# A change to a kernel

A Trainium2 kernel in raw Bass. Each change is traced through the code before it is run; then its result is given, and at the end why.

## The inputs

From the reference program:

~~~python
D_MODEL = 1024
BATCH = 1
SEQ = 512
DEPTH = 1
MEM_LEN = 256
A_HEADS = 8
A_HEAD_DIM = 64
A_WIDTH = A_HEADS * A_HEAD_DIM
MOBA_BLOCK = 256
MOBA_TOPK = 3
Q_BLOCK = 128
G_HEADS = 4
G_WIDTH = D_MODEL - A_WIDTH
G_HEAD_V = G_WIDTH // G_HEADS
G_KEY_WIDTH = G_WIDTH // 2
G_HEAD_K = G_KEY_WIDTH // G_HEADS
G_GATE_RANK = 16
G_GATE_NORM = 16.0
G_CHUNK = 64
MIX_WIDTH = A_WIDTH + G_WIDTH
IN_SPLITS = (A_WIDTH, A_WIDTH, A_WIDTH, G_KEY_WIDTH, G_KEY_WIDTH, G_WIDTH, G_GATE_RANK, G_WIDTH)
IN_COLS = 3 * A_WIDTH + 2 * G_KEY_WIDTH + G_WIDTH + G_GATE_RANK + G_WIDTH
X_HEADS = 4
X_HEAD_DIM = D_MODEL // X_HEADS
D_FF = 4 * D_MODEL
RP_BUCKETS = 32
RP_MAX_DIST = 128
EPS = 1e-6
GMLP_WIDTH = 512
GMLP_GROUPS = 4
GMLP_GROUP_DIM = GMLP_WIDTH // GMLP_GROUPS
CHUNK = 128
ATTN_PATTERNS = ((128, 1), (512, 4), (2048, 16))
N_ATTN_GROUPS = len(ATTN_PATTERNS)
HEADS_PER_GROUP = 4
HEAD_DIM = 128
ATTN_GROUP_WIDTH = HEADS_PER_GROUP * HEAD_DIM
ROPE_DIM = HEAD_DIM // 4
def setup_inputs(seed=0):
    out = dict(first_inputs(seed))
    for name, value in second_inputs(seed + 1).items():
        if name != "x":
            out[name + "_2"] = value
    return out
def setup_inputs(seed=0):
    import zlib
    import numpy as np
    out = dict(_drawn_inputs(seed))
    spreads = {}
    factors = {'norm_xattn': 8.0,
     'norm_mem': 6.001,
     'b_gate_2': 8.0,
     'ln_v_bias_2': 5.854,
     'norm_mlp': 3.855}
    for name, (base, spread) in spreads.items():
        noise = np.random.default_rng([zlib.crc32(name.encode()), seed]).standard_normal(out[name].shape)
        drawn = base * np.exp(spread * noise) if base else spread * noise
        out[name] = __import__('jax').numpy.asarray(drawn.astype(out[name].dtype))
    for name, factor in factors.items():
        out[name] = (out[name] * factor).astype(out[name].dtype)
    return out
~~~

## The kernel

This version passes the check below. Parts that the changes do not touch are left out, as marked.

~~~python
import math
from contextlib import ExitStack
from itertools import chain
import numpy as np
import concourse.bass as bass
from concourse import mybir
F32 = mybir.dt.float32
F32R = mybir.dt.float32r
I32 = mybir.dt.int32
ACT = mybir.ActivationFunctionType
ALU = mybir.AluOpType
AX = mybir.AxisListType
P = 128
T = 512
TT = T // P
D = 1024
KC = D // P
M = 256
# ... lines 19 to 25 left out
B_HEADS, B_DIM = 4, 128
PATTERNS = 3
RADIUS = 64
ROPE_DIM = 32
# ... lines 30 to 74 left out
INTO = ("q1", (0, 0), "q6", "q5", "q7", (0, 1), (1, 0))
# ... lines 76 to 83 left out
        self.kind, self.banks, self.fill = kind, banks, fill
        self.n, self.h, self.p = n, h, p
        self.out, self.major, self.src, self.dst = out, major, src, dst
        self.rows, self.half, self.bank, self.blk, self.mid = rows, half, bank, blk, mid
        self.first, self.splits = first, splits
        self.ready, self.qk_ready, self.after = ready, qk_ready, after
        self.tiles, self.gains, self.chunks, self.row, self.row_n = tiles, gains, chunks, row, row_n
        self.of = of
# ... lines 92 to 95 left out
        self.part, self.sum_a, self.sq = part, sum_a, sq
        self.nth, self.halved, self.mode, self.made = nth, halved, mode, made
# ... lines 98 to 101 left out
class Schedule:
# ... lines 103 to 109 left out
        self.mine, self.coming = [], [self.unit(("first", t)) for t in range(4)]
# ... lines 111 to 127 left out
    def add(self, kind, banks=(), counts=(), **more):
        fields = dict(more)
        for name, n in dict(counts).items():
            fields[name] = self.count(name, n)
        st = Step(kind, list(banks), [self.fill(b) for b in banks], **fields)
        (self.items if self.body is None else self.body).append(st)
        return st
# ... lines 135 to 177 left out
        elif kind in UNITS:
# ... lines 179 to 182 left out
        self.before = (list(self.fills), dict(self.counts), self.group, self.n_units, self.n_raw, self.n_down)
# ... lines 184 to 195 left out
        more = self.turns - 1
# ... lines 197 to 213 left out
        for _ in self.bank_steps(*args, **more):
            pass
    def bank_steps(self, out, major, src, rows=KC, banks=4, halves=1, ready=None, blk=0, mid=None, dst=None, p=None,
             after=None, fused=False, pairs=False, by_tile=False, halved=None, of=None, in_parts=False, banks_at=None):
        g, together = self.group, []
        self.group += 1
        self.mine = self.coming
# ... lines 221 to 281 left out
        for _ in steps:
# ... lines 283 to 285 left out
    def products(self, dst, first=False):
        g = self.group
        self.group += 1
        self.mine = self.coming
# ... lines 290 to 293 left out
        place = {u.slot: j for j, u in enumerate(self.mine)}
        ends = []
        squared = self.count("sq", 0)
        sums = self.add("sums", counts={"sum_a": 4}, sq=squared, held=self.count("lo_a", 0)).sum_a
        held = self.count("lo_a", 7)
        for j in range(7):
# ... lines 300 to 302 left out
            for u in self.coming:
                after = place.get(u.slot, -1)
                if after + 1 == j:
                    splits.append(self.split_of(u, [ends[after]] if after >= 0 else [(3, self.fills_of(3))]))
            ends.append((bank + 1, self.cell(self.fills[bank + 1] + 1, ("bank", bank + 1))))
            yield self.add("product", banks, n=j, dst=dst, first=first, splits=splits,
                           units=[self.placed(self.mine[j])], held=held, of=ends, sum_a=sums, sq=squared)
        self.last_bank = 5
def at(count, turn, plus=0):
    value, growth = count
    if turn is None or growth == 0:
        return value + plus
    assert value + plus > 0
# ... lines 316 to 326 stand in the diff
    s.applied, s.scaled_at, s.rstd_at, s.gained = [None] * TT, [None] * TT, {}, {}
    s.turned, s.added = {}, {}
    def go(steps, n):
        for _ in range(n):
            next(steps, None)
    def scale_rms(src, tt, at_):
        if at_ == "evac":
            at_ = ready()
        return s.add("scale_rms", src=src, n=tt, ready=at_)
    def scale_by(src, tt):
        st = s.add("scale", counts={"rstd": 1, "xn": 1}, src=src, n=tt)
        if tt == 0:
            s.scaled = st.xn
    def scale(src, tt, at_):
        scale_rms(src, tt, at_)
        scale_by(src, tt)
    def transposed(tiles, gains, dst, src, of=None):
        chunks = [4, 5, 6, 7, 0, 1, 2, 3] if src == "mix" else list(range(KC))
        st = s.add("turn", range(KC), {"hi": KC}, tiles=tiles, gains=gains, dst=dst, src=src, chunks=chunks,
                   ready=all_out() if src == "mix" else None, of=of)
        return [(chunks.index(c), st.fill[chunks.index(c)], 1) for c in range(KC)]
    def norm(gain, dst, tiles=TT, of=None):
# ... lines 349 to 358 left out
    def moments(mode, tt, yg=None):
        st = s.add("moments", (), {"rstd": 1}, mode=mode, n=tt, yg=yg, mean=s.added["mix" if mode == "mix" else (mode, tt)])
# ... lines 361 to 364 left out
        st = s.add("apply", (), counts, mode=mode, n=tt, rstd=[s.rstd_at[mode, tt], 0],
                   made=None if from_psum else [s.gained[mode, tt], 0], ready=s.gained[mode, tt] if from_psum else None)
# ... lines 367 to 371 left out
        st = s.add("again", (), {"rstd": 1, "sq_sum": 2}, n=tt, xrows=s.applied[tt], mean=s.added["again", tt])
        s.rstd_at["again", tt] = st.rstd[0]
    def gain(tt):
        st = s.add("gain", (), {"xn": 2}, n=tt, rstd=[s.rstd_at["again", tt], 0])
# ... lines 376 to 378 left out
        st = s.add("turn2", (b, b + 1), mode=mode, n=tt, xn=s.scaled_at[tt])
# ... lines 380 to 397 left out
    def filled_by(st):
        return [(b, f, 1) for b, f in zip(st.banks, st.fill)]
    def run_mlp(dst, after_last, last):
        def up(after=None):
# ... lines 402 to 405 left out
        sums = s.count("sum_a", 4)
# ... lines 407 to 412 left out
        for _ in range(2):
# ... lines 414 to 417 left out
        up(after="fold")
        after_last()
        steps = s.bank_steps("add", "tok", "parts", rows=4, halves=2, dst=dst)
# ... lines 421 to 424 left out
        last(s.bank_steps("add", "tok", "act", rows=4, halves=2, dst=dst, by_tile=True))
# ... lines 426 to 463 left out
    def weights(p):
        turned_p.append(s.add("sa_t", SCORES, n=p, held=s.count("shares_t", 2)))
# ... lines 466 to 468 left out
        st = s.add("mem_turn", banks, {"hi": len(chunks)}, chunks=chunks, xn=s.scaled)
# ... lines 470 to 492 left out
    st = s.add("og_turn", (4, 5, 6, 7), {"hi": 4})
# ... lines 494 to 514 left out
    xo = s.ahead(s.bank_steps("add", "tok", "mid", dst="x", blk=0, in_parts=True))
# ... lines 516 to 530 left out
    tile_by_tile(s.bank_steps("add", "tok", "mid", dst="x", blk=1), lambda tt: scale("x", tt, "evac"))
# ... lines 532 to 536 left out
        for dst in ("q", "k"):
# ... lines 538 to 558 left out
        of = []
# ... lines 560 to 567 left out
        go(s.project0, 4)
    s.gemm("up", "T", "act", ready=act_ready, pairs=True)
    run_mlp("x", lambda: s.add("load2", ready=all_out()), first_end)
    go(s.project0, 16)
# ... lines 572 to 579 stand in the diff
            go(steps, 1)
            t = s.add("bt_t", t_banks, h=h, p=p, ready=filled_by(qk))
            early = p > 0 and h + 1 < B_HEADS
            if early:
# ... lines 584 to 590 stand in the diff
        s.add("stats", p=p, ready=all_out())
    attended, v_done = all_out(), ready()
    steps = s.bank_steps("u", "T", "act")
    go(steps, 1)
# ... lines 595 to 606 left out
    s.add("ybsplit", counts={"hi": 1}, ready=filled_by(ya))
    for n in range(2, 4):
        s.gemm("gate", "T", "act", blk=n)
    s.gemm("bra", "T", "mid", rows=4, halves=2, mid=0, ready=filled_by(ya))
    s.gemm("merge", "T", "mid", rows=4, halves=2, mid=1, after="yb")
    merged_ready = [(b, count, half - 1) for half in range(2) for b, count, _ in ready()]
# ... lines 613 to 619 left out
        st = next(steps)
# ... lines 621 to 636 left out
    of = []
# ... lines 638 to 654 left out
def two_blocks(nc, a, out):
    s = make_schedule()
    with ExitStack() as ctx:
# ... lines 658 to 689 left out
        ident = const("ident", [P])
        cols = const("cols", [NCOLS])
        row = const("row", [D])
# ... lines 693 to 711 left out
        band = const("band", [3 * P])
# ... lines 713 to 757 left out
        p_x = [place(f"p_x{h}", spot(n)[0], [TT, M], skip=spot(n)[1] * KB) for h, n in enumerate((0, 1, 0, 3))]
        pt_x = [place(f"pt_x{h}", spot(h)[0], [MT, T], skip=(spot(h)[1] + 8) * KB) for h in range(X_HEADS)]
        sq = place("sq", "v", [4, T])
        s1, s2, s3, s4 = (place(name, "u", [2, 2 * P], skip=2 * n * KB) for n, name in enumerate(("s1", "s2", "s3", "s4")))
# ... lines 762 to 767 left out
        top_, low_ = slice(0, 2 * P), slice(2 * P, T)
        parts = (sq[:, 0:2, top_], sq[:, 2:4, top_], s2[:], s1[:], s3[:], s4[:], sq[:, 2:4, low_])
        part_sums = (0, 0, 3, 1, 2, 4, 0)
        sums = {dst: place(f"sums_{dst}", where, [4, 2, 512]) for dst, where in (("x", "y"), ("y", "x"))}
        sums_of = {dst: {f"q{n}": sums[dst][:, k] for k, n in enumerate((1, 6, 5, 7))} for dst in "xy"}
        slot = lambda name, n, shape, skip=0: place(name, *(("y", shape, F32, 8 * KB * n + skip) if n < 2 else
                                                           ("uv"[n - 2], shape, F32, skip) if n < 4 else
# ... lines 775 to 781 stand in the diff
        pt_band, pt_own = slot("pt_band", 4, [n_band], 8 * n_band), slot("pt_own", 4, [n_own], 8 * n_own)
        pt_b = lambda st: pt_band if st.p == 0 else pt_own
        v_b = slot("v_b", 3, [TT, 4 * P])
        u_b = [slot(f"u_b{p}", (0, 5, 1)[p], [B_HEADS, T]) for p in range(PATTERNS)]
# ... lines 786 to 794 left out
        psum = ctx.enter_context(nc.psum_tensor("banks", [P, 8, 512], F32))
        bias_dram = nc.dram_tensor("bias_dram", [A_HEADS, REL], F32).ap()
        skew_dram = nc.dram_tensor("skew_dram", [A_HEADS, P, REL], F32).ap()
        stat_dram = nc.dram_tensor("stat_dram", [PATTERNS, T, B_HEADS * 2], F32).ap()
        x_dram = nc.dram_tensor("x_dram", [P, TT * D], F32).ap()
        share_dram = nc.dram_tensor("share_dram", [PATTERNS, T * B_HEADS], F32).ap()
        bank_done = [sem(f"bank_done{b}") for b in range(8)]
        bank_free = [sem(f"bank_free{b}") for b in range(8)]
# ... lines 803 to 918 left out
        def blocks_of(p):
            return BAND if p == 0 else OWN
        block = ctx.enter_context(nc.Block())
        @block.sync
        def _(sp):
            sp.dma_start(ident[:], a["ident"]).then_inc(cols_in, 16)
# ... lines 925 to 927 left out
            for t in range(4):
                sp.dma_start(w_first[:, t, :], a["weights"][t]).then_inc(first_in[t], 16)
            def load(kind, slot, tile, free, turn):
                wait(sp, lo_w, at(free, turn))
                t = at(tile, turn)
                src = a["weights"][t] if isinstance(t, int) else a["weights"][bass.ds(t, 1)].rearrange("o p w -> p (o w)")
                if kind == "raw":
                    sp.dma_start(w_raw[:, slot, :], src).then_inc(raw_in[slot], 16)
                else:
                    sp.dma_start(w_down[:, slot, :], src).then_inc(down_in[slot], 16)
# ... lines 938 to 966 left out
        def _(pe):
# ... lines 968 to 975 left out
            def begin(bank, count, turn):
                wait(pe, bank_free[bank], at(count, turn))
# ... lines 978 to 1054 left out
            def handle(st, turn):
# ... lines 1056 to 1063 left out
                elif k == "turn2":
                    src = h_tok if st.mode == "final" else y
# ... lines 1066 to 1082 left out
                elif k == "turn":
                    for n, tt in [(n, tt) for tt in range(st.tiles) for n in range(KC)]:
# ... lines 1085 to 1089 left out
                        if n == 0 and st.of in (None, "opening"):
                            pe.wait_ge(xn_made, at(st.src, turn, tt + 1))
# ... lines 1092 to 1201 left out
                elif k == "sa_t":
                    for n in range(2 * len(CAUSAL)):
# ... lines 1204 to 1207 left out
                        if n % 4 == 0:
                            begin(b, st.fill[n // 4], turn)
                        mm = pe.transpose(psum[:, b, n % 4 * P:n % 4 * P + P], p_a[(2 * st.n + head) % 4][:, block * P:block * P + P], ident[:])
                        if n % 4 == 3:
                            mm.then_inc(bank_done[b], 1)
                elif k == "sa_pv":
                    b = st.banks[0]
                    begin(b, st.fill[0], turn)
                    wait_ready(pe, st.ready, turn)
                    for i in range(TT):
                        for j in range(i + 1):
                            n = CAUSAL.index((i, j))
# ... lines 1220 to 1224 left out
                elif k == "bt_t":
                    blocks, src = blocks_of(st.p), p_b(st)
                    wait_ready(pe, st.ready, turn)
                    for n in range(len(blocks)):
# ... lines 1229 to 1235 stand in the diff
                    if st.ready is not None:
                        wait_ready(pe, st.ready, turn)
                    for n in range(2):
                        b = st.banks[n]
                        begin(b, st.fill[n], turn)
# ... lines 1241 to 1245 left out
                elif k == "ca_t":
                    pe.wait_ge(px_made, st.h + 1)
                    for mt in range(MT):
                        b = st.banks[mt]
                        begin(b, st.fill[mt], turn)
                        for tt in range(TT):
                            mm = pe.transpose(psum[:, b, tt * P:tt * P + P], p_x[st.h][:, tt, mt * P:mt * P + P], ident[:])
                        mm.then_inc(bank_done[b], 1)
                elif k == "ca_pv":
                    wait_ready(pe, st.ready, turn)
                    for e in range(2):
                        b = st.banks[e]
                        begin(b, st.fill[e], turn)
                        at_e = st.h * X_DIM + e * P
                        for mt in range(MT):
                            mm = pe.matmul(psum[:, b, :], vx[:, mt, at_e:at_e + P], pt_x[st.h][:, mt, :],
                                           start=(mt == 0), stop=(mt == MT - 1))
                        mm.then_inc(bank_done[b], 1)
                elif k == "bt_qk":
# ... lines 1265 to 1278 stand in the diff
                        begin(b, st.fill[0], turn)
                        for i in range(TT):
                            mm = pe.matmul(psum[:, b, i * P:i * P + P], q_b[:, st.h, i * P:i * P + P],
# ... lines 1282 to 1297 stand in the diff
                    for g in range(4):
                        begin(SIDE[g], st.fill[g], turn)
                        for c in range(TT):
                            mm = pe.matmul(psum[:, SIDE[g], c * P:c * P + P], vt[:, c, g * P:g * P + P], ws_t[:, g, :],
# ... lines 1302 to 1306 left out
        def _(act):
            step = [0]
            def then(ins):
                step[0] += 1
                ins.then_inc(act_step, 1)
                act.wait_ge(act_step, step[0])
            def split(st, turn):
                for n, slot, kind, raw, load, free in st.splits:
# ... lines 1315 to 1319 left out
                    elif kind in ("b11", "b21", "b22"):
                        act.wait_ge(down_in[("b11", "b12", "b21", "b22").index(kind)], at([16 * load[0], 16 * load[1]], turn, 16))
                    else:
                        act.wait_ge(sum_w, at([4 * load[0], 4 * load[1]], turn, ("t1", "t2", "t3", "t4").index(kind) + 1))
                    act.activation(w_hi[:, slot, :], landed(kind, raw), ACT.Copy).then_inc(hi_w, 1)
            def part_hi(st, j, turn):
                if part_sums[j]:
                    act.wait_ge(sum_a, at(st.sum_a, turn, part_sums[j]))
                act.activation(a_hi[:, j], parts[j], ACT.Copy).then_inc(hi_a, 1)
            def tables():
                act.preload_act_table_set("natural_log_exp_and_others")
            def rms(slot, width, signal):
                then(act.activation(lnv[:, slot], sumsq[:, slot], ACT.Ln, bias=eps[:, 0:1], scale=1.0 / width))
                act.activation(rstd[:, slot], lnv[:, slot], ACT.Exp, scale=-0.5).then_inc(signal, 1)
            def gemm(st, turn):
# ... lines 1335 to 1339 left out
                if plain is not None and plain[3]:
                    filled()
                    act.activation(plain[0], plain[1], ACT.Copy, scale=plain[2]).then_inc(bank_free[b], 1)
# ... lines 1343 to 1353 left out
                elif st.out == "up":
                    filled()
                    wait(act, lo_a, at(st.part, turn))
# ... lines 1357 to 1381 left out
                elif st.out == "merge":
                    act.wait_ge(merged, at(st.merged, turn, 1))
                    act.activation(act_hi[:, 4 * st.half + b, :], gate[st.half][:, b, :], ACT.Copy).then_inc(hi_made, 1)
            def handle(st, turn):
                k = st.kind
                if k == "start":
                    split(st, turn)
                    if st.n == 1:
                        act.wait_ge(glr_in, 16)
                        act.wait_ge(pad_made, 3)
                        act.activation(g_hi[:, :, 0:G_RANK], g_raw[:], ACT.Copy).then_inc(glr_hi, 1)
# ... lines 1393 to 1402 left out
                elif k == "whole":
                    act.wait_ge(sq_made, at(st.sq, turn))
                    act.wait_ge(lo_a, at(st.held, turn))
                    if st.dst == "parts":
                        act.activation(a_hi[:, 2], sq[:, 0:2, low_], ACT.Copy).then_inc(hi_a, 1)
                    else:
                        for c in range(4):
                            act.activation(act_hi[:, c, :], sq[:, c, :], ACT.Copy).then_inc(hi_a, 1)
# ... lines 1411 to 1416 left out
                elif k == "scale_rms":
                    src, junk = (mem, memn) if st.src == "mem" else (x, y)
# ... lines 1419 to 1431 left out
                elif k == "square":
                    tt, part = st.n, slice(512 * st.half, 512 * st.half + 512)
# ... lines 1434 to 1444 left out
                elif k == "moments":
# ... lines 1446 to 1455 left out
                    act.activation(one(rstd, 0), one(lnv, 0), ACT.Exp, scale=-0.5).then_inc(rstd_made, 1)
                elif k == "row2":
                    then(act.activation(lnv[:, 4:8], sumsq[:, 0:4], ACT.Ln, bias=eps[:, 0:1]))
                    act.activation(rstd[:, 4:8], lnv[:, 4:8], ACT.Exp, scale=-0.5).then_inc(rstd_made, 1)
                elif k == "again":
                    tt = st.n
                    halves = [sumsq[:, tt:tt + 1], sumsq[:, 12 + tt:13 + tt]]
                    for half in range(2):
                        act.wait_ge(x_rows, at(st.xrows, turn, half + 1))
                        part = slice(512 * half, 512 * half + 512)
# ... lines 1466 to 1470 left out
                    act.activation(rstd[:, 4 + tt:5 + tt], lnv[:, 4 + tt:5 + tt], ACT.Exp, scale=-0.5).then_inc(rstd_made, 1)
                elif k == "turned":
# ... lines 1473 to 1475 left out
                    act.activation(act_hi[:, 4 * g:4 * g + 4, st.n * P:st.n * P + P], psum[:, b, :].rearrange("q (c t) -> q c t", c=4),
                                   ACT.Copy).then_inc(hi_made, 1)
                elif k == "turn":
                    act.wait_ge(cols_in, 32)
                    for n_c, c in enumerate(st.chunks):
                        b, n = n_c, P * st.tiles
                        wait(act, bank_done[b], at(st.fill[n_c], turn, 1))
                        act.activation(act_hi[:, c, :], psum[:, b, 0:n], ACT.Copy, scale=col(st.gains[c], c)).then_inc(hi_made, 1)
                elif k == "gate":
# ... lines 1485 to 1492 left out
                    act.activation(ex_g[:], ex_g[:], ACT.Exp, scale=1.0 / G_NORM).then_inc(lev_exp, 1)
                elif k == "level":
                    n = st.n + 2 if st.n < len(LEVELS) else 1
                    if n < len(LEVELS):
                        act.wait_ge(lev_diff, 2 * n + 2)
                        act.activation(ex_g[:], ex_g[:], ACT.Exp, scale=1.0 / G_NORM).then_inc(lev_exp, 1)
                elif k == "farprep":
# ... lines 1500 to 1504 left out
                    act.activation(k_far[:], k_far[:], ACT.Exp, scale=1.0 / G_NORM).then_inc(far_exp, 1)
                elif k == "far":
                    for n in range(0, len(PAIRS), 2):
                        b = SIDE[n % 4]
                        act.wait_ge(bank_done[b], at(st.fill[n], turn, 1))
                        act.activation(a_far[:, n % 2, n - n % 2:n - n % 2 + 2].rearrange("q t c i -> q (t c i)"), psum[:, b, :], ACT.Copy).then_inc(bank_free[b], 1)
# ... lines 1511 to 1518 left out
                elif k == "mem_turn":
                    act.wait_ge(cols_in, 32)
                    for n, c in enumerate(st.chunks):
                        b = st.banks[n // 2]
                        act.wait_ge(bank_done[b], at(st.fill[n // 2], turn, 1))
                        act.activation(mem_hi[:, c, :], psum[:, b, n % 2 * M:n % 2 * M + M], ACT.Copy, scale=col("norm_mem", c)).then_inc(hi_made, 1)
                elif k == "og_turn":
                    for c, b in enumerate(st.banks):
                        act.wait_ge(bank_done[b], at(st.fill[c], turn, 1))
                    for c, b in enumerate(st.banks):
                        act.activation(mid_hi[1][:, c, :], psum[:, b, :], ACT.Copy, scale=col("g_norm")).then_inc(hi_made, 1)
                elif k == "sa_qk":
                    for head, i, bank, c0, upto in ((0, 3, 0, 0, 1), (1, 3, 2, 0, 2), (0, 2, 1, 0, 4), (0, 0, 1, 3 * P, 4),
# ... lines 1532 to 1534 left out
                        ins = act.activation(p_a[h % 4][:, n * P:(n + i + 1) * P], psum[:, b, c0:c0 + P * (i + 1)], ACT.Exp,
                                             bias=nmax[:, h, i:i + 1], accum_out=den[:, h, i:i + 1])
                        if i == 3 or c0 > 0:
                            ins.then_inc(bank_free[b], 1)
                elif k == "sa_t":
                    for g, b in enumerate(st.banks):
                        act.wait_ge(bank_done[b], at(st.fill[g], turn, 1))
                        act.activation(pt_a[:, 512 * g:512 * g + 512], psum[:, b, :], ACT.Copy).then_inc(bank_free[b], 1)
                elif k == "sa_pv":
                    act.wait_ge(bank_done[2], at(st.fill[0], turn, 1))
                    act.activation(mid_hi[0][:, st.n, :], psum[:, 2, :], ACT.Copy).then_inc(hi_made, 1)
                elif k == "bt_t":
                    dst = pt_b(st)
                    n = len(blocks_of(st.p))
                    for part in range(0, (n + 3) // 4, 2):
                        w, b = min(4, n - 4 * part) * P, st.banks[part]
                        act.wait_ge(bank_done[b], at(st.fill[part], turn, 1))
                        act.activation(dst[:, 4 * part * P:4 * part * P + w], psum[:, b, 0:w], ACT.Copy).then_inc(bank_free[b], 1)
                elif k == "ca_qk":
                    act.wait_ge(smax, at(st.smax, turn, 1))
                    for tt in range(TT):
                        b = st.banks[tt // 2]
                        ins = act.activation(p_x[st.h][:, tt, :], psum[:, b, tt % 2 * M:tt % 2 * M + M], ACT.Exp,
                                             bias=nmax[:, st.h, tt:tt + 1], scale=rstd[:, tt:tt + 1], accum_out=den[:, st.h, tt:tt + 1])
                        if tt % 2:
                            ins.then_inc(bank_free[b], 1)
                elif k == "ca_t":
                    b = st.banks[0]
                    act.wait_ge(bank_done[b], at(st.fill[0], turn, 1))
                    act.activation(pt_x[st.h][:, 0, :], psum[:, b, :], ACT.Copy).then_inc(bank_free[b], 1)
                elif k == "ca_pv":
                    for e in range(2):
                        b, c = st.banks[e], 2 * st.h + e
# ... lines 1568 to 1586 stand in the diff
                    act.wait_ge(joint_diff, 1)
                    act.activation(ex[:], ex[:], ACT.Exp, scale=B_DIM ** -0.5).then_inc(joint_exp, 1)
                elif k == "lnv":
                    tables()
                    act.wait_ge(vn_stats, 1)
                    then(act.activation(lnv[:, 0:TT], vmean[:, :, 1], ACT.Ln, bias=eps[:, 0:1]))
                    act.activation(rstd[:, 0:TT], lnv[:, 0:TT], ACT.Exp, scale=-0.5).then_inc(rstd_made, 1)
                elif k == "ya":
                    act.wait_ge(merged, at(st.merged, turn, 1))
                    act.activation(mid_hi[0][:, st.n, :], ya_sum[:, st.n % 2, :], ACT.Copy).then_inc(hi_made, 1)
                elif k == "ybsplit":
                    act.wait_ge(yb_sum, 1)
                    wait_ready(act, st.ready, turn)
                    act.activation(mid_hi[1][:], u_b[0][:], ACT.Copy).then_inc(hi_made, 1)
# ... lines 1601 to 1604 left out
        def _(dve):
            step = [0]
            def then(ins):
                step[0] += 1
                ins.then_inc(dve_step, 1)
                dve.wait_ge(dve_step, step[0])
# ... lines 1611 to 1615 left out
            def fold(st):
# ... lines 1617 to 1631 left out
                dve.wait_ge(fold_made, "xy".index(st.dst) + 1)
            def gemm(st, turn):
# ... lines 1634 to 1646 left out
                elif st.out == "add":
# ... lines 1648 to 1652 left out
                    part = dst[:, st.nth, col0:col0 + 512]
                    dve.tensor_tensor(part, psum[:, b, :], part, ALU.add).then_inc(bank_free[b], 1)
# ... lines 1655 to 1676 left out
            def handle(st, turn):
# ... lines 1678 to 1687 left out
                elif k == "product":
                    dst = {"x": x, "y": y}[st.dst]
                    for t, b in enumerate(st.banks):
# ... lines 1691 to 1694 left out
                        if kept:
                            part = sums_of[st.dst][INTO[st.n]][:, t, :]
                        else:
                            rows, cols = INTO[st.n]
                            part = dst[:, 2 * rows + t, 512 * cols:512 * cols + 512]
                        if st.first and (kept or st.dst == "y"):
                            dve.tensor_copy(part, psum[:, b, :]).then_inc(bank_free[b], 1)
                        else:
                            dve.tensor_tensor(part, psum[:, b, :], part, ALU.add).then_inc(bank_free[b], 1)
# ... lines 1704 to 1709 left out
                elif k == "scale":
                    src, dst = (mem, memn) if st.src == "mem" else (x, y)
                    tt = st.n
                    dve.wait_ge(rstd_made, at(st.rstd, turn, 1))
                    dve.tensor_scalar(dst[:, tt, :], src[:, tt, :], rstd[:, tt:tt + 1], None, ALU.mult).then_inc(xn_made, 1)
                elif k == "square" and st.half == 1:
                    wait_ready(dve, st.ready, turn)
                    dve.wait_ge(row_in, 16 * st.row_n)
                    src = x if st.mode == "final" else y
                    dve.tensor_tensor(gained[st.mode][:, st.n, 512:D], src[:, st.n, 512:D], row[:, 512:D], ALU.mult).then_inc(xg_last, 1)
                    dve.wait_ge(xg_last, at(st.made, turn, 1))
                elif k == "apply":
# ... lines 1722 to 1731 left out
                    elif st.mode == "mix":
                        dve.wait_ge(x_rows, TT)
                        for half in range(2):
                            part = slice(512 * half, 512 * half + 512)
# ... lines 1736 to 1738 left out
                    else:
                        dve.wait_ge(x_again, 16)
                        for half in range(2):
                            part = slice(512 * half, 512 * half + 512)
# ... lines 1743 to 1749 left out
                elif k == "gain":
# ... lines 1751 to 1753 left out
                    for half in range(2):
                        part = slice(512 * half, 512 * half + 512)
                        dve.scalar_tensor_tensor(y[:, tt, part], x[:, tt, part], rstd[:, 4 + tt:5 + tt], row3[:, part], ALU.mult, ALU.mult
                                                 ).then_inc(xn_made, 1)
                elif k == "lowered":
# ... lines 1759 to 1761 left out
                    part = (slice(None), slice(4 * g, 4 * g + 4), slice(st.n * P, st.n * P + P))
# ... lines 1763 to 1774 left out
                elif k == "gate":
                    for pair in range(2):
                        dve.wait_ge(gate_abs, pair + 1)
                        ins = dve.tensor_scalar(lev[0][:, pair, :], psum[:, 5 + pair, :], col("b_gate", pair), 0.0, ALU.add, ALU.min)
                        ins.then_inc(bank_free[5 + pair], 1)
# ... lines 1780 to 1783 left out
                    for pair in range(2):
                        for tt in range(TT):
                            part = slice(tt * P, tt * P + P)
                            ins = dve.tensor_tensor_scan(cum[:, pair, part], lev[0][:, pair, part], lev[0][:, pair, part], 0.0,
                                                         ALU.add, ALU.bypass)
                        ins.then_inc(cum_made, 1)
# ... lines 1790 to 1814 left out
                elif k == "farprep":
                    dve.wait_ge(cum_made, 2)
                    for pair in range(2):
                        for tt in range(TT):
                            part = slice(tt * P, tt * P + P)
# ... lines 1820 to 1850 left out
                elif k == "mem_turn":
                    for n, c in enumerate(st.chunks):
# ... lines 1853 to 1855 left out
                        ins = dve.scalar_tensor_tensor(mem_lo[:, c, :], psum[:, b, n % 2 * M:n % 2 * M + M], col("norm_mem", c), mem_hi[:, c, :],
                                                       ALU.mult, ALU.subtract)
                        if n % 2 == 1:
                            ins.then_inc(bank_free[b], 1)
# ... lines 1860 to 1864 left out
                elif k == "sa_qk":
                    if st.n == 0:
                        dve.wait_ge(near_in, 16)
                    for head, i, bank, c0 in ((0, 3, 0, 0), (1, 3, 2, 0), (0, 2, 1, 0), (0, 0, 1, 3 * P), (1, 2, 3, 0), (1, 0, 3, 3 * P)):
# ... lines 1869 to 1872 left out
                        dve.tensor_reduce(nmax[:, h, i:i + 1], psum[:, b, c0:end], AX.X, ALU.max, negate=True).then_inc(smax, 1)
                    b, both = st.banks[4], slice(2 * st.n, 2 * st.n + 2)
                    dve.wait_ge(bank_done[b], at(st.fill[4], turn, 1))
                    pair = psum[:, b, :].rearrange("q (h k) -> q h k", h=2)
                    then(dve.tensor_tensor(pair, pair, near[:, both, :], ALU.add))
                    dve.tensor_reduce(nmax[:, both, 1], pair, AX.X, ALU.max, negate=True).then_inc(smax, 1)
                elif k == "sa_scale":
                    both = slice(2 * st.n, 2 * st.n + 2)
                    wait_ready(dve, st.ready, turn)
                    then(dve.reciprocal(rden[:, both, :], den[:, both, :]))
                    for h in (2 * st.n, 2 * st.n + 1):
                        for i in range(TT):
                            n = CAUSAL.index((i, 0))
                            part = p_a[h % 4][:, n * P:(n + i + 1) * P]
                            ins = dve.tensor_scalar(part, part, rden[:, h, i:i + 1], None, ALU.mult)
                        ins.then_inc(shares_made, 1)
                elif k == "sa_pv":
                    dve.wait_ge(hi_made, at(st.hi, turn, 1))
                    dve.tensor_tensor(mid_lo[0][:, st.n, :], psum[:, 2, :], mid_hi[0][:, st.n, :], ALU.subtract).then_inc(bank_free[2], 1)
                elif k == "bt_t":
                    dst = pt_b(st)
# ... lines 1894 to 1900 stand in the diff
                    b = st.banks[0]
                    dve.tensor_reduce(nmax[:, st.h, :], psum[:, b:b + 2, :].rearrange("q b (t m) -> q (b t) m", t=2), AX.X, ALU.max,
                                      negate=True).then_inc(max_x, 1)
                    dve.wait_ge(max_x, at(st.nmax, turn, 1))
# ... lines 1905 to 1920 left out
                elif k == "rope":
# ... lines 1922 to 1928 left out
                    for h in range(B_HEADS):
                        rows = slice(ROPE_DIM * h, ROPE_DIM * h + ROPE_DIM)
                        ins = dve.tensor_tensor(per_pattern(qk_b[st.dst][st.p][0:ROPE_DIM, h, :], st.p), natural(pack[rows, :], st.p),
                                                natural(turned[rows, :], st.p), ALU.add)
                    ins.then_inc(roped, 1)
                elif k == "bt_qk":
# ... lines 1935 to 1946 stand in the diff
                        dve.wait_ge(bank_done[b], at(st.fill[0], turn, 1))
                        v = psum[:, b, :].rearrange("q (t k) -> q t k", t=TT)
                        mask = band[:, P:2 * P] if st.p == 1 else own[:]
                        then(dve.tensor_tensor(v, v, over(mask, TT), ALU.add))
# ... lines 1951 to 1956 stand in the diff
                    then(dve.tensor_tensor(least[:], low[:, 0], low[:, 1], ALU.min))
                    then(dve.tensor_tensor(least[:], least[:], low[:, 2], ALU.min))
                    for p in range(PATTERNS):
                        ins = dve.tensor_tensor(ex[:, p], least[:], low[:, p], ALU.subtract)
                    ins.then_inc(joint_diff, 1)
                    dve.wait_ge(joint_exp, 1)
                    for p in range(PATTERNS):
                        ins = dve.tensor_tensor(zd[:, p], ex[:, p], d_[:, p], ALU.mult)
                    then(ins)
# ... lines 1966 to 1968 left out
                    for p in range(PATTERNS):
                        ins = dve.tensor_tensor(share[:, p], ex[:, p], zd[:, 0], ALU.mult)
                    ins.then_inc(share_made, 1)
                elif k == "ybsum":
                    wait_ready(dve, st.ready, turn)
                    for p in (1, 2):
                        dve.wait_ge(wide_in[p], 16)
                        then(dve.tensor_tensor(u_b[p][:], u_b[p][:], wide[p][:].rearrange("q t h -> q h t"), ALU.mult))
                    then(dve.tensor_tensor(u_b[1][:], u_b[1][:], u_b[2][:], ALU.add))
                    dve.wait_ge(yb_first, 1)
                    dve.tensor_tensor(u_b[0][:], u_b[0][:], u_b[1][:], ALU.add).then_inc(yb_sum, 1)
                elif k == "lnv":
                    for tt in range(TT):
                        wait_ready(dve, st.ready[tt:tt + 1], turn)
                        ins = dve.bn_stats(vstat[:, tt, :], vt[:, tt, :])
                    then(ins)
                    for tt in range(TT):
                        ins = dve.bn_aggr(vmean[:, tt, :], vstat[:, tt, :])
                    ins.then_inc(vn_stats, 1)
# ... lines 1988 to 2003 left out
                elif k == "ybsplit":
                    dve.wait_ge(hi_made, at(st.hi, turn, 1))
                    dve.tensor_tensor(mid_lo[1][:], u_b[0][:], mid_hi[1][:], ALU.subtract).then_inc(yb_split, 1)
# ... lines 2007 to 2009 left out
        def _(pool):
# ... lines 2011 to 2015 left out
            def load_row(parts):
                for name, c0, n in parts:
                    pool.dma_start(row[:, c0:c0 + n], a[name].partition_broadcast(P)).then_inc(row_in, 16)
# ... lines 2019 to 2021 left out
            def handle(st, turn):
# ... lines 2023 to 2082 left out
                elif k == "load2":
# ... lines 2084 to 2087 left out
                    pool.dma_start(band[:], a["band"]).then_inc(b2_in, 16)
# ... lines 2089 to 2098 left out
                elif k == "square" and st.half == 0:
# ... lines 2100 to 2103 left out
                    src = x if st.mode == "final" else y
                    pool.tensor_tensor(gained[st.mode][:, st.n, 0:512], src[:, st.n, 0:512], row[:, 0:512], ALU.mult).then_inc(xg_first, 1)
# ... lines 2106 to 2128 left out
                elif k == "ybsum":
                    pool.wait_ge(wide_in[0], 16)
                    wait_ready(pool, st.ready, turn)
                    pool.tensor_tensor(u_b[0][:], u_b[0][:], wide[0][:].rearrange("q t h -> q h t"), ALU.mult).then_inc(yb_first, 1)
                elif k == "stats":
                    wait_ready(pool, st.ready, turn)
                    src, dst = mden[:, st.p].rearrange("q t h s -> q t (h s)"), stat_dram[st.p]
                    if st.p == 0:
                        pool.dma_start(dst.rearrange("(t q) v -> q t v", t=TT), src).then_inc(stat_out, 16)
                    else:
                        pool.dma_start(dst.rearrange("(m r) v -> m r v", r=4), src).then_inc(stat_out, 16)
# ... lines 2140 to 2148 left out
            def level(n, st):
# ... lines 2150 to 2152 left out
                q_, k_ = view(qk_g[:, 0:2, :]), view(qk_g[:, 2:4, :])
# ... lines 2154 to 2197 left out
    tiles = []
    for name, r0, rows, c0, n in GROUPS:
# ... lines 2200 to 2205 left out
    a["weights"] = np.concatenate(tiles)
# ... lines 2207 to 2226 left out
~~~

## The check

Each version is built for the chip and then run in the instruction-level simulator with its race detector on. The run must end, and the outputs must be finite and agree with the reference within bounds. A version can fail by a data race, a semaphore race, a deadlock, NaN or inf, wrong values, a read of memory that it has not written, or a refusal by the build. The simulator fills memory that was never written with NaN and refuses most reads of bytes that still belong to an earlier tile.

## Change 1, to the kernel above

~~~diff
--- before.py
+++ after.py
@@ -316,11 +316,12 @@
     return turn * growth + (value + plus)
 SIDE = (4, 5, 6, 7)
 CAUSAL = [(i, k) for i in range(TT) for k in range(i + 1)]
-BAND = [(i, k) for i in range(TT) for k in range(max(0, i - 1), min(TT, i + 2))]
+BAND = [(n // 2, (n + 1) // 2) for n in range(2 * TT - 1)]
 OWN = [(i, i) for i in range(TT)]
 SCORES = (3, 4, 5, 6, 7)
 SCORE_PLACES = [(0, 3, 0, 0), (1, 3, 2, 0), (0, 2, 1, 0), (1, 2, 3, 0), (0, 1, 4, 0), (1, 0, 3, 3 * P), (0, 0, 1, 3 * P), (1, 1, 4, 2 * P)]
-BAND_PLACES = [(1, 0, 0, True), (2, 1, 0, True), (0, 2, 0, False), (3, 2, 2 * P, True)]
+WINDOW = 2 * P
+BAND_PLACES = [(0, RADIUS, WINDOW - RADIUS), (1, 0, WINDOW), (2, 0, WINDOW), (3, 0, WINDOW - RADIUS)]
 PAIRS = [(j, i) for i in range(TT) for j in range(i)]
 def make_schedule():
     s = Schedule()
@@ -572,8 +573,8 @@
     for p in range(PATTERNS):
         s.gemm("v2", "tok", "act", p=p)
         v_ready, mine = ready(), roped[0]
-        qk_banks = lambda h: (4, 5, 6) if p == 0 else (4 + h % 2,)
-        t_banks = (4, 5, 6) if p == 0 else (6,)
+        qk_banks = lambda h: (4, 5) if p == 0 else (4 + h % 2,)
+        t_banks = (4, 5) if p == 0 else (6,)
         steps = project(p + 1) if p + 1 < PATTERNS else s.bank_steps("v", "tok", "act")
         qk = s.add("bt_qk", qk_banks(0), {"smax": 1}, h=0, p=p, roped=mine)
         for h in range(B_HEADS):
@@ -584,7 +585,7 @@
                 qk = s.add("bt_qk", qk_banks(h + 1), {"smax": 1}, h=h + 1, p=p, roped=mine)
             if p + 1 < PATTERNS:
                 go(steps, 1)
-            s.add("bt_pv", (7,), h=h, p=p, ready=filled_by(t) + (v_ready if h == 0 else []))
+            s.add("bt_pv", (6, 7) if p == 0 else (7,), h=h, p=p, ready=filled_by(t) + (v_ready if h == 0 else []))
             if not early and h + 1 < B_HEADS:
                 qk = s.add("bt_qk", qk_banks(h + 1), {"smax": 1}, h=h + 1, p=p, roped=mine)
         go(steps, 16)
@@ -775,7 +776,7 @@
                                                            ("mid", shape, F32, 8 * KB * (n - 4) + skip)))
         qk_b = {"q": [slot(f"q_b{p}", (6, 1, 6)[p], [B_HEADS, T]) for p in range(PATTERNS)],
                 "k": [slot(f"k_b{p}", (7, 2, 7)[p], [B_HEADS, T]) for p in range(PATTERNS)]}
-        n_band, n_own = len(BAND) * P, len(OWN) * P
+        n_band, n_own = TT * WINDOW, len(OWN) * P
         p_band = [slot(f"p_band{n}", 4, [n_band], n * 4 * n_band) for n in range(2)]
         p_own = [slot(f"p_own{n}", 4, [n_own], n * 4 * n_own) for n in range(2)]
         p_b = lambda st: (p_band if st.p == 0 else p_own)[st.h % 2]
@@ -1229,7 +1230,8 @@
                         b = st.banks[n // 4]
                         if n % 4 == 0:
                             begin(b, st.fill[n // 4], turn)
-                        mm = pe.transpose(psum[:, b, n % 4 * P:n % 4 * P + P], src[:, n * P:n * P + P], ident[:])
+                        c0 = n * P + (RADIUS if st.p == 0 else 0)
+                        mm = pe.transpose(psum[:, b, n % 4 * P:n % 4 * P + P], src[:, c0:c0 + P], ident[:])
                         if n % 4 == 3 or n == len(blocks) - 1:
                             mm.then_inc(bank_done[b], 1)
                 elif k == "ca_qk":
@@ -1265,14 +1267,14 @@
                     pe.wait_ge(roped, at(st.roped, turn, 1))
                     q_b, k_b = qk_b["q"][st.p], qk_b["k"][st.p]
                     if st.p == 0:
-                        for i, n, c0, ends in BAND_PLACES:
-                            b = st.banks[n]
-                            if c0 == 0:
-                                begin(b, st.fill[n], turn)
-                            ks = [kt for q_, kt in BAND if q_ == i]
-                            mm = pe.matmul(psum[:, b, c0:c0 + P * len(ks)], q_b[:, st.h, i * P:i * P + P],
-                                           k_b[:, st.h, ks[0] * P:(ks[-1] + 1) * P], start=True, stop=True)
-                            if ends:
+                        for i, lo, w in BAND_PLACES:
+                            b = st.banks[i // 2]
+                            if i % 2 == 0:
+                                begin(b, st.fill[i // 2], turn)
+                            c0, k0 = i % 2 * WINDOW + lo, i * P - RADIUS + lo
+                            mm = pe.matmul(psum[:, b, c0:c0 + w], q_b[:, st.h, i * P:i * P + P], k_b[:, st.h, k0:k0 + w],
+                                           start=True, stop=True)
+                            if i % 2 == 1:
                                 mm.then_inc(bank_done[b], 1)
                     else:
                         b = st.banks[0]
@@ -1282,16 +1284,26 @@
                                            k_b[:, st.h, i * P:i * P + P], start=True, stop=True)
                         mm.then_inc(bank_done[b], 1)
                 elif k == "bt_pv":
-                    begin(7, st.fill[0], turn)
+                    for b, fill in zip(st.banks, st.fill):
+                        begin(b, fill, turn)
                     wait_ready(pe, st.ready, turn)
-                    blocks = blocks_of(st.p)
-                    for i in range(TT):
-                        ks = [kt for q_, kt in blocks if q_ == i]
-                        for kt in ks:
-                            n = blocks.index((i, kt))
-                            mm = pe.matmul(psum[:, 7, i * P:i * P + P], v_b[:, kt, st.h * P:st.h * P + P],
-                                           pt_b(st)[:, n * P:n * P + P], start=(kt == ks[0]), stop=(kt == ks[-1]))
-                    mm.then_inc(bank_done[7], 1)
+                    mine = slice(st.h * P, st.h * P + P)
+                    if st.p == 0:
+                        apart, summed = (psum[:, b, :] for b in st.banks)
+                        for i in range(TT):
+                            pe.matmul(summed[:, i * P:i * P + P], v_b[:, i, mine], pt_band[:, 2 * i * P:2 * i * P + P],
+                                      start=True, stop=(i == 0))
+                            if i > 0:
+                                both = pt_band[:, (2 * i - 1) * P:2 * i * P]
+                                later = pe.matmul(apart[:, (i - 1) * P:i * P], v_b[0:RADIUS, i, mine], both[0:RADIUS], start=True, stop=True)
+                                earlier = pe.matmul(summed[:, i * P:i * P + P], v_b[RADIUS:P, i - 1, mine], both[RADIUS:P],
+                                                    start=False, stop=True)
+                        later.then_inc(bank_done[st.banks[0]], 1)
+                        earlier.then_inc(bank_done[st.banks[1]], 1)
+                    else:
+                        for i in range(TT):
+                            mm = pe.matmul(psum[:, 7, i * P:i * P + P], v_b[:, i, mine], pt_own[:, i * P:i * P + P], start=True, stop=True)
+                        mm.then_inc(bank_done[7], 1)
                 elif k == "spatial":
                     pe.wait_ge(ws_in, 32)
                     pe.wait_ge(vn_made, TT)
@@ -1568,19 +1580,20 @@
                         act.wait_ge(bank_done[b], at(st.fill[e], turn, 1))
                         act.activation(mid_hi[c // 4][:, c % 4, :], psum[:, b, :], ACT.Copy).then_inc(hi_made, 1)
                 elif k == "bt_qk":
-                    blocks = blocks_of(st.p)
                     act.wait_ge(smax, at(st.smax, turn, 1))
-                    places = BAND_PLACES if st.p == 0 else [(i, 0, i * P, i == TT - 1) for i in range(TT)]
-                    for i, b_n, c0, ends in places:
-                        ks = [n for n, (q_, _) in enumerate(blocks) if q_ == i]
-                        w, b = len(ks) * P, st.banks[b_n]
-                        ins = act.activation(p_b(st)[:, ks[0] * P:ks[0] * P + w], psum[:, b, c0:c0 + w], ACT.Exp,
+                    for i in range(TT):
+                        if st.p == 0:
+                            _, lo, w = BAND_PLACES[i]
+                            b, c0, p0, ends = st.banks[i // 2], i % 2 * WINDOW + lo, i * WINDOW + lo, i % 2 == 1
+                        else:
+                            b, c0, p0, w, ends = st.banks[0], i * P, i * P, P, i == TT - 1
+                        ins = act.activation(p_b(st)[:, p0:p0 + w], psum[:, b, c0:c0 + w], ACT.Exp,
                                              bias=nbias[:, st.h, i:i + 1], scale=B_DIM ** -0.5,
                                              accum_out=mden[:, st.p, i, st.h, 1:2])
                         if ends:
                             ins.then_inc(bank_free[b], 1)
                 elif k == "bt_pv":
-                    act.wait_ge(bank_done[7], at(st.fill[0], turn, 1))
+                    act.wait_ge(bank_done[7], at(st.fill[-1], turn, 1))
                     act.activation(natural(u_b[st.p][:, st.h, :], st.p), per_pattern(psum[:, 7, :], st.p), ACT.Copy
                                    ).then_inc(bank_free[7], 1)
                 elif k == "joint":
@@ -1894,7 +1907,7 @@
                     if st.p == 0:
                         b = st.banks[1]
                         dve.wait_ge(bank_done[b], at(st.fill[1], turn, 1))
-                        dve.tensor_copy(dst[:, 4 * P:8 * P], psum[:, b, :]).then_inc(bank_free[b], 1)
+                        dve.tensor_copy(dst[:, 4 * P:7 * P], psum[:, b, 0:3 * P]).then_inc(bank_free[b], 1)
                 elif k == "ca_qk":
                     for n in range(2):
                         dve.wait_ge(bank_done[st.banks[n]], at(st.fill[n], turn, 1))
@@ -1935,12 +1948,11 @@
                     if st.p == 0 and st.h == 0:
                         dve.wait_ge(x_rows, TT)
                     if st.p == 0:
-                        for i, b_n, c0, _ in BAND_PLACES:
-                            b, w = st.banks[b_n], P * len([1 for q_, _ in BAND if q_ == i])
-                            dve.wait_ge(bank_done[b], at(st.fill[b_n], turn, 1))
-                            m0 = P if i == 0 else 0
+                        for i, lo, w in BAND_PLACES:
+                            b, c0 = st.banks[i // 2], i % 2 * WINDOW + lo
+                            dve.wait_ge(bank_done[b], at(st.fill[i // 2], turn, 1))
                             rows = psum[:, b, c0:c0 + w]
-                            then(dve.tensor_tensor(rows, rows, band[:, m0:m0 + w], ALU.add))
+                            then(dve.tensor_tensor(rows, rows, band[:, P - RADIUS + lo:P - RADIUS + lo + w], ALU.add))
                             ins = dve.tensor_reduce(mden[:, st.p, i, st.h, 0:1], rows, AX.X, ALU.max, negate=True)
                     else:
                         b = st.banks[0]
@@ -1951,6 +1963,11 @@
                         ins = dve.tensor_reduce(mden[:, st.p, :, st.h, 0], v, AX.X, ALU.max, negate=True)
                     then(ins)
                     dve.tensor_scalar(nbias[:, st.h, :], mden[:, st.p, :, st.h, 0], B_DIM ** -0.5, None, ALU.mult).then_inc(smax, 1)
+                elif k == "bt_pv" and st.p == 0:
+                    dve.wait_ge(bank_done[6], at(st.fill[0], turn, 1))
+                    dve.wait_ge(bank_free[7], at(st.fill[1], turn, 1))
+                    part = u_b[0][:, st.h, 0:(TT - 1) * P]
+                    dve.tensor_tensor(part, psum[:, 6, 0:(TT - 1) * P], part, ALU.add).then_inc(bank_free[6], 1)
                 elif k == "joint":
                     dve.wait_ge(nat_in, 16)
                     low, d_ = nat[:, :, :, :, 0], nat[:, :, :, :, 1]
~~~

### Trace

1. Hunks in order.
   - `BAND` becomes 7 pairs, `WINDOW` = 256 is added, and `BAND_PLACES` becomes (tile, lo, width).
   - In the schedule, pattern 0 scores and transposes use banks (4, 5), and pattern 0 `bt_pv` uses (6, 7).
   - `n_band` goes from 1280 to 1024 columns.
   - The PE transpose source is offset by `RADIUS`.
   - PE scores use 256-wide windows.
   - PE `bt_pv` is split into `apart` (bank 6) and `summed` (bank 7), with half-height operands.
   - ACT exp is re-addressed, and its `bt_pv` waits on `fill[-1]`.
   - The DVE transpose copy takes 384 columns.
   - The DVE mask is re-sliced.
   - A new DVE `bt_pv` branch adds bank 6 into `u_b[0]`.

2. Window geometry. A query at row r of tile i with radius 64 reaches offsets -64 to 191 from the tile start, which is 256 columns. Keys come from `k0 = i * P - RADIUS + lo`.
   - i=0: lo 64, k0 0, w 192, keys 0..191.
   - i=1: k0 64, keys 64..319.
   - i=2: keys 192..447.
   - i=3: k0 320, w 192, keys 320..511.

   No index leaves [0, 512), and no key within the radius is dropped.

3. PSUM places for the scores. Tile 0 takes bank 4 columns 64..255 and tile 1 takes 256..511. Tile 2 takes bank 5 columns 0..255 and tile 3 takes 256..447. Each output stays inside one 2 KiB bank. Every matmul has `start=True, stop=True`, so clearing the bits over the bank harms nothing. `begin` runs at i=0 and i=2, and `bank_done` rises at i=1 and i=3. That is one increment for each fill.

4. Does the mask line up? In the removed code tile 0 used `band` from column P and the others from 0, so column c means key offset c-128. The new start is `P - RADIUS + lo`. For i=0 it is 128 (offset 0), and for i=1 it is 64 (offset -64). The largest end is 320, below the 384 of `const("band", [3 * P])`. The slices agree. The constant's values are built in unseen lines. The in-place PSUM add is still followed by `then`, and `nbias` still follows the final `then(ins)`.

5. ACT writes `p_b` at `i * WINDOW + lo`: 64..255, 256..511, 512..767 and 768..959. It frees bank 4 after i=1 and bank 5 after i=3, so once each. The transposes read `c0 = n * P + 64`: n=0 reads 64..191, n=3 reads 448..575, and n=6 reads 832..959. Could a column that was never written be read? The union is 64..959, exactly what was written.

6. Content of the blocks. n=0 is tile 0 against keys 0..127. n=1 covers columns 192..319: the first 64 are tile 0 with keys 128..191, and the next 64 are tile 1 with keys 64..127. After the transpose, partitions 0..63 hold keys 128..191 for queries of tile 0, and partitions 64..127 hold keys 64..127 for queries of tile 1. n=6 is tile 3's own block. Block 2i is own(i), and block 2i-1 lies between i-1 and i.

7. Evacuation. With n=7, ACT's `range(0, (7 + 3) // 4, 2)` is part 0 only: bank 4, 512 columns. DVE copies bank 5 columns 0..383 to 512..895. PE increments `bank_done` at n=3 and n=6. Both banks are filled and freed once. `ready=filled_by(t)` covers banks 4 and 5, hence both writers of `pt_band`.

8. PE `bt_pv`, trip i=1. The own product `pt_band[:, 256:384]` starts columns 128..255 of bank 7. `both` is 128..255, block 1. `later` takes `v_b[0:64, 1]`, keys 128..191, into `apart` 0..127, queries of tile 0, as step 6 requires. `earlier` takes `v_b[64:128, 0]`, keys 64..127, into `summed` 128..255. At i=3, `both` is block 5, `later` goes to `apart` 256..383, and `earlier` to `summed` 384..511. Tile 3 has no later keys and tile 0 has no earlier ones. Both operands of each half product start on the same partition, 0 or 64, which is a legal row tile.

9. Accumulation bits. Does a new `start=True` in bank 7 damage an open sum? Own(i) clears the bank and sets its columns, and `earlier` at once adds to those same columns. The next start comes only after that group is finished, and finished data is not cleared. Bank 6 never accumulates.

10. Row tiles. The Trainium skill's PSUM page says writes from different row tiles of one tiling mode into one bank and quadrant can collide. Row tile 0 writes only bank 6, and row tile 64 writes only bank 7. The full-height own product shares bank 7 with row tile 64, but it occupies those same rows, and that page reports the collision for tiles of one mode. The TensorE page has matmuls start and complete in program order, so the increments on the final `later` and final `earlier` cover all earlier products.

11. Fills of banks 6 and 7. ACT waits for `bank_done[7]` at `fill[-1]`, the bank 7 fill; for patterns 1 and 2 the list has one entry, so nothing shifts. DVE waits for `bank_done[6]` at fill+1, then for `bank_free[7]` at fill+1, which is ACT's copy into `u_b[0]`. It then adds 384 columns and frees bank 6. That operation has one PSUM input, one SBUF input and an fp32 SBUF output, all legal. Heads alternate strictly, because `begin` for both banks waits for the frees. ACT never waits for this DVE step within the head, so no cycle forms.

12. Who reads `u_b[0]` afterwards? Pool's `ybsum` does, after `wait_ready`. Pattern 1's `bt_t` fills bank 6 only after `bank_free[6]` shows DVE's add, and later attention steps depend on that fill. The body of `all_out` is unseen, but any wait on the last fill of bank 6 or 7 carries this order. For p=0 `natural` and `per_pattern` are unseen; the flat DVE slice needs token order, which the band itself uses.

13. Reuse in slot 4. `p_band` lies at bytes 0 and 4096, and `pt_band` at 8192..12287, smaller than before. `pt_own` at 4096..6143 now overlaps `p_band[1]`, last read by the transposes of head 3. ACT writes `pt_own` only after `bank_done[6]` of a later PE transpose, and PE completes in order. Rewriting `pt_band` for the next head: ACT waits for `bank_done[7]` on the last product, and DVE waits for a later transpose in bank 5. Both are ordered.

14. Weighing. No fault is found in indices, counts, legality or order. The riskiest new access is DVE's read-modify-write of `u_b[0]` after ACT's copy, and `dve.wait_ge(bank_free[7], at(st.fill[1], turn, 1))` closes it. The remaining doubt is the half-height products and the unseen helpers. The forecast is a pass.

Verdict before the run: it passes the check (chance of passing: 90 in 100).

### Result

The version passed the check. It also gave the right result on a Trainium2 chip.

## Why change 1 passed

A near version failed with a data race:

~~~text
PsumBankConflict: PSUM bank conflict (core 0): PE WRITE(banks) and the earlier PE WRITE(banks) both use PSUM bank 7, partitions 0-31, and nothing orders them: the earlier instruction is PE instruction #4037 and engine PE is only synchronized with PE instructions through #4009. PSUM collision: two Tensor Engine matmuls from different row tiles (stationary operands at SBUF partitions 64 and 0, tiling mode 64x128) write the same PSUM bank quadrant (partitions 0-127 and 0-127) without ordering. The PE array runs different row tiles of one tiling mode concurrently; on trn2 this is NRT error 1004 (PSUM_COLLISION) at 4 or more fp32 columns per matmul and silently wrong sums at 1-2 columns.
[cut]
~~~

From that version to this one:

~~~diff
--- before.py
+++ after.py
@@ -1290,15 +1290,15 @@
                     mine = slice(st.h * P, st.h * P + P)
                     if st.p == 0:
-                        spot_of = lambda i: psum[:, st.banks[i % 2], i // 2 * P:i // 2 * P + P]
-                        weights = lambda n: pt_band[:, n * P:n * P + P]
+                        apart, summed = (psum[:, b, :] for b in st.banks)
                         for i in range(TT):
-                            mm = pe.matmul(spot_of(i), v_b[:, i, mine], weights(2 * i), start=True, stop=False)
-                            if i == 0:
-                                continue
-                            for rows, here, there in ((slice(0, RADIUS), i - 1, i), (slice(RADIUS, P), i, i - 1)):
-                                mm = pe.matmul(spot_of(here), v_b[rows, there, mine], weights(2 * i - 1)[rows], start=False,
-                                               stop=here < i or i == TT - 1)
-                                if i == TT - 1:
-                                    mm.then_inc(bank_done[st.banks[here % 2]], 1)
+                            pe.matmul(summed[:, i * P:i * P + P], v_b[:, i, mine], pt_band[:, 2 * i * P:2 * i * P + P],
+                                      start=True, stop=(i == 0))
+                            if i > 0:
+                                both = pt_band[:, (2 * i - 1) * P:2 * i * P]
+                                later = pe.matmul(apart[:, (i - 1) * P:i * P], v_b[0:RADIUS, i, mine], both[0:RADIUS], start=True, stop=True)
+                                earlier = pe.matmul(summed[:, i * P:i * P + P], v_b[RADIUS:P, i - 1, mine], both[RADIUS:P],
+                                                    start=False, stop=True)
+                        later.then_inc(bank_done[st.banks[0]], 1)
+                        earlier.then_inc(bank_done[st.banks[1]], 1)
                     else:
                         for i in range(TT):
@@ -1594,11 +1594,5 @@
                             ins.then_inc(bank_free[b], 1)
                 elif k == "bt_pv":
-                    for b, fill in zip(st.banks, st.fill):
-                        act.wait_ge(bank_done[b], at(fill, turn, 1))
-                    if st.p == 0:
-                        for side, b in enumerate(st.banks):
-                            act.activation(u_b[0][:, st.h, :].rearrange("q (j s t) -> q s j t", s=2, t=P)[:, side],
-                                           psum[:, b, 0:2 * P].rearrange("q (j t) -> q j t", j=2), ACT.Copy).then_inc(bank_free[b], 1)
-                        return
+                    act.wait_ge(bank_done[7], at(st.fill[-1], turn, 1))
                     act.activation(natural(u_b[st.p][:, st.h, :], st.p), per_pattern(psum[:, 7, :], st.p), ACT.Copy
                                    ).then_inc(bank_free[7], 1)
@@ -1970,4 +1964,9 @@
                     then(ins)
                     dve.tensor_scalar(nbias[:, st.h, :], mden[:, st.p, :, st.h, 0], B_DIM ** -0.5, None, ALU.mult).then_inc(smax, 1)
+                elif k == "bt_pv" and st.p == 0:
+                    dve.wait_ge(bank_done[6], at(st.fill[0], turn, 1))
+                    dve.wait_ge(bank_free[7], at(st.fill[1], turn, 1))
+                    part = u_b[0][:, st.h, 0:(TT - 1) * P]
+                    dve.tensor_tensor(part, psum[:, 6, 0:(TT - 1) * P], part, ALU.add).then_inc(bank_free[6], 1)
                 elif k == "joint":
                     dve.wait_ge(nat_in, 16)
~~~

The easiest place to break is the pair of half-height products in `bt_pv`. One has its stationary operand at partition 0 (`v_b[0:RADIUS, i, mine]`), the other at partition 64 (`v_b[RADIUS:P, i - 1, mine]`).

The PSUM page and the message give the deciding rule: different row tiles of one tiling mode may not write one bank and quadrant unordered. Queue order on PE does not supply that order.

The passing version sends every `later` to `apart` (bank 6) and every `earlier` to `summed` (bank 7). The full-height products in bank 7 are not of the 64-row mode. DVE joins the banks after `bank_done[6]` and `bank_free[7]`, so ACT's copy into `u_b[0]` precedes the add.

The near version chose the bank by tile, `st.banks[i % 2]`. At i=1, bank 7 got rows 64..127 of `v_b` (here=1). At i=2 it got rows 0..63 (here=1 again), with only a full-height product into bank 6 between. At i=3 it got rows 64..127 once more (here=3). The message reports row tiles 64 and 0 in bank 7, likely one of these neighbouring pairs; it does not name which. The near version has no chip run shown, but the page and the message both give error 1004 for such a collision. The passing version was right on the chip.

The trace in hindsight. The forecast was right. Step 10 decided it: row tile 0 writes only bank 6 and row tile 64 only bank 7, which is what the near version lacked. Step 9 closed the accumulation bits, and step 11 closed the DVE add. Step 14 ranked the DVE add as riskiest, while the near version's failure lay in the products of step 10. 

Steps 4 and 12 rested on left-out lines: the values of `band`, the body of `all_out`, and `natural` with `per_pattern`. The pass and the right chip result settle the `band` values and the token order for these inputs. The race detector found no unordered reader of `u_b[0]`.

To carry over. When a change splits TensorE contractions into partial-height products, list for each PSUM bank and quadrant the start partitions of the stationary operands written there, and check that different row tiles of one mode never share it unordered.
